# A change to a kernel

A Trainium2 kernel in Tile. Each change is traced through the code before it is run; then its result is given, and at the end why.

## The inputs

From the reference program:

~~~python
D_MODEL = 2048
BATCH = 1
SEQ = 512
DEPTH = 2
CTX_LEN = 256
GRID_W = 64
EPS = 1e-6
NEG = -1e30
N_MOD = 3
A_HEADS = 4
A_DK = 128
A_DV = 128
A_WIDTH = A_HEADS * A_DV
B_HEADS = 4
B_DH = 128
B_WIDTH = B_HEADS * B_DH
C_Q_HEADS = 8
C_KV_HEADS = 2
C_DH = 128
C_WIDTH = C_Q_HEADS * C_DH
MIX_WIDTH = A_WIDTH + B_WIDTH + C_WIDTH
CHUNK = 64
CONV_WIDTH = 3
ATTN_BLOCK = 128
WINDOW = 128
ROPE_BASE = 10000.0
ROPE_AXIS_DIM = C_DH // 2
PROJ_LAYOUT = (
    ('a_q', A_HEADS * A_DK), ('a_f_fwd', A_HEADS * A_DK), ('a_f_bwd', A_HEADS * A_DK),
    ('a_i', A_WIDTH), ('a_gate', A_WIDTH),
    ('b_q', B_WIDTH), ('b_k', B_WIDTH), ('b_v', B_WIDTH), ('b_o', B_WIDTH),
    ('b_gates', 4 * B_HEADS), ('b_z', B_WIDTH),
    ('c_q', C_WIDTH), ('c_k', C_KV_HEADS * C_DH), ('c_v', C_KV_HEADS * C_DH), ('c_z', C_WIDTH),
)
PROJ_WIDTH = 3 * A_HEADS * A_DK + 2 * A_WIDTH + 5 * B_WIDTH + 4 * B_HEADS + 2 * C_WIDTH + 2 * C_KV_HEADS * C_DH
_drawn_inputs = setup_inputs
def setup_inputs(seed: int = 0) -> dict:
    key = jax.random.key(seed)
    ks = jax.random.split(key, 16)
    nrm = jax.random.normal
    x = nrm(ks[0], (BATCH, SEQ, D_MODEL), jnp.float32)
    c = nrm(ks[1], (BATCH, D_MODEL), jnp.float32)
    ctx = nrm(ks[2], (BATCH, CTX_LEN, D_MODEL), jnp.float32)
    c_ctx = nrm(ks[3], (D_MODEL,), jnp.float32)
    w_mod = nrm(ks[4], (DEPTH, D_MODEL, N_MOD * D_MODEL), jnp.float32) * D_MODEL ** -0.5
    b_mod = 0.02 * nrm(ks[5], (DEPTH, N_MOD * D_MODEL), jnp.float32)
    g_pre = 1.0 + 0.05 * nrm(ks[6], (DEPTH, D_MODEL), jnp.float32)
    g_post = 1.0 + 0.05 * nrm(ks[7], (DEPTH, D_MODEL), jnp.float32)
    w_in = nrm(ks[8], (DEPTH, D_MODEL, PROJ_WIDTH), jnp.float32) * D_MODEL ** -0.5
    hgrn_lb_logits = nrm(ks[9], (DEPTH, 2 * A_HEADS * A_DK), jnp.float32)
    mlstm_conv_w = nrm(ks[10], (DEPTH, CONV_WIDTH, 2 * B_WIDTH), jnp.float32) * CONV_WIDTH ** -0.5
    i_bias = 0.1 * nrm(ks[11], (DEPTH, 2, 1, B_HEADS), jnp.float32)
    f_bias = 3.0 + 3.0 * jax.random.uniform(ks[12], (DEPTH, 2, 1, B_HEADS), jnp.float32)
    mlstm_gate_bias = jnp.concatenate([i_bias, f_bias], axis=2).reshape(DEPTH, 4 * B_HEADS)
    attn_sink = nrm(ks[13], (DEPTH, C_Q_HEADS), jnp.float32)
    w_out = nrm(ks[14], (DEPTH, MIX_WIDTH, D_MODEL), jnp.float32) * MIX_WIDTH ** -0.5
    return {'x': x, 'c': c, 'ctx': ctx, 'c_ctx': c_ctx, 'w_mod': w_mod, 'b_mod': b_mod,
            'g_pre': g_pre, 'g_post': g_post, 'w_in': w_in, 'hgrn_lb_logits': hgrn_lb_logits,
            'mlstm_conv_w': mlstm_conv_w, 'mlstm_gate_bias': mlstm_gate_bias,
            'attn_sink': attn_sink, 'w_out': w_out}
def setup_inputs(seed=0):
    import zlib
    import numpy as np
    out = dict(_drawn_inputs(seed))
    spreads = {}
    factors = {'hgrn_lb_logits': 4.815, 'attn_sink': 8.0}
    for name, (base, spread) in spreads.items():
        noise = np.random.default_rng([zlib.crc32(name.encode()), seed]).standard_normal(out[name].shape)
        drawn = base * np.exp(spread * noise) if base else spread * noise
        out[name] = jnp.asarray(drawn.astype(out[name].dtype))
    for name, factor in factors.items():
        out[name] = (out[name] * factor).astype(out[name].dtype)
    return out
~~~

## The kernel

This version passes the check below. Parts that the changes do not touch are left out, as marked.

~~~python
from contextlib import ExitStack
import numpy as np
import concourse.bass as bass
import concourse.tile as tile
from concourse import mybir
F32 = mybir.dt.float32
F32R = mybir.dt.float32r
I32 = mybir.dt.int32
AF = mybir.ActivationFunctionType
ALU = mybir.AluOpType
AX = mybir.AxisListType
P = 128
D = 2048
KT = 16
NL = 512
NC = 256
NT = NL + NC
XW = NL + 2 + NC
CO = NL + 2
DEPTH = 2
# ... lines 21 to 23 left out
COLP = [0, 128, 256, 384, CO, CO + 128]
COLN = [0, 128, 256, 384, 512, 640]
# ... lines 26 to 39 left out
NAMES = tile_names()
TIDX = {n: i for i, n in enumerate(NAMES)}
LAST_CTX = {"bg"} | {f"{p}{h}" for p in ("af", "ab", "ai", "bk", "bv") for h in range(4)} | {
    "ck0", "ck1", "cv0", "cv1"}
def emit(tc, I, out, cfg=None, dbg=None):
    nc = tc.nc
    cfg = cfg or {}
    layers = cfg.get("layers", DEPTH)
    only = cfg.get("only", None)
    ctx = ExitStack()
# ... lines 50 to 56 stand in the diff
    def sps(n, name):
        return psS.tile([P, 512], F32, tag="s", name=name)[:, 0:n]
    def dump(name, ap):
        if dbg is not None and name in dbg:
            nc.sync.dma_start(dbg[name], ap)
    def cload(name, shape):
        t = const.tile(shape, F32, name="c_" + name)
        nc.sync.dma_start(t, I[name])
        return t
    cc = cload("cc", [P, KT, 2])
# ... lines 67 to 69 left out
    sel = cload("sel", [P, 2])
    ident = cload("ident", [P, P])
    lbl = cload("lbl", [P, DEPTH, 8])
    convw = cload("convw", [P, DEPTH, 8, 3])
    gbias = cload("gbias", [P, DEPTH])
# ... lines 75 to 89 stand in the diff
    lb_mx = const.tile([P, 8], F32, name="lb_mx")
    lb_e = const.tile([P, 2, 8], F32, name="lb_e")
    def emit_lb():
        V.tensor_tensor(out=lb_mx, in0=lbl[:, 0], in1=lbl[:, 1], op=ALU.max)
        for j in range(2):
            V.tensor_tensor(out=lb_e[:, j], in0=lbl[:, j], in1=lb_mx, op=ALU.subtract)
        S.activation(out=lb_e, in_=lb_e, func=AF.Exp)
        V.tensor_tensor(out=lb_mx, in0=lb_e[:, 0], in1=lb_e[:, 1], op=ALU.add)
        V.reciprocal(out=lb_mx, in_=lb_mx)
        for j in range(2):
            V.tensor_tensor(out=lb_e[:, j], in0=lb_e[:, j], in1=lb_mx, op=ALU.mult)
        V.tensor_tensor(out=lbt[:, 0], in0=lb_e[:, 0], in1=lb_e[:, 1], op=ALU.add)
        V.tensor_tensor(out=lbt[:, 0], in0=lbt[:, 0], in1=lb_e[:, 0], op=ALU.subtract)
        V.tensor_scalar(out=lbt[:, 1], in0=lbt[:, 0], scalar1=-1.0, scalar2=1.0,
                        op0=ALU.mult, op1=ALU.add)
    def rsqrt_cols(pool, ss, n, mult, tag):
        r = pool.tile([P, 8], F32, tag=tag + "r", name=tag + "r")[:, 0:n]
# ... lines 107 to 121 stand in the diff
        ps = sps(n, "ssps")
        for j, c in enumerate(cols):
            T.matmul(ps[:, j:j + 1], acc[:, c:c + P], one, start=True, stop=True)
# ... lines 125 to 161 stand in the diff
            T.matmul(p2[:, 2 * j:2 * j + 2], mo[:, j * P:j * P + P], sel, start=True, stop=True)
        f0 = 4 * n
        V.tensor_tensor(out=modt[l][:, f0:f0 + 4, :], in0=p2.rearrange("p (a b) -> p a b", b=2),
                        in1=bmod[:, l, f0:f0 + 4].unsqueeze(2).to_broadcast([P, 4, 2]), op=ALU.add)
        k0 = 4 * (n % 4)
        ks = slice(k0, k0 + 4)
        if n < 4:
            S.copy(out=shh[l][:, ks], in_=modt[l][:, ks])
            V.tensor_tensor(out=shl[l][:, ks], in0=modt[l][:, ks], in1=shh[l][:, ks].bitcast(F32),
                            op=ALU.subtract)
        elif n < 8:
            V.scalar_tensor_tensor(out=gs[l][:, ks], in0=modt[l][:, f0:f0 + 4], scalar=1.0,
                                   in1=gpre[:, l, ks].unsqueeze(2).to_broadcast([P, 4, 2]),
                                   op0=ALU.add, op1=ALU.mult)
        else:
            V.tensor_tensor(out=gg[l][:, ks], in0=modt[l][:, f0:f0 + 4],
# ... lines 178 to 253 stand in the diff
            return up.tile([P, 776], F32, tag="z", name=name, bufs=2)
        def E_(name):
            return up.tile([P, 776], F32, tag="e", name=name, bufs=2)
        def small(tag, n, bufs=2):
            return up.tile([P, n], F32, tag=tag, name=tag, bufs=bufs)
# ... lines 259 to 269 stand in the diff
            for j, (c0, n) in enumerate(((0, NL), (CO, NC))):
                if j == 1 and is_lat(nm):
                    continue
                b = dst[:, NL + j:NL + j + 1]
                if extra is None:
                    V.tensor_scalar(out=dst[:, c0:c0 + n], in0=dst[:, c0:c0 + n], scalar1=b,
                                    scalar2=None, op0=ALU.add)
                else:
                    V.tensor_scalar(out=dst[:, c0:c0 + n], in0=dst[:, c0:c0 + n], scalar1=b,
                                    scalar2=extra, op0=ALU.add, op1=ALU.add)
            return dst
        def width(nm):
            return NL if is_lat(nm) else XW
        def silu_inplace(z, w, mul=None):
            e = E_("sg")
            S.activation(out=e[:, 0:w], in_=z[:, 0:w], func=AF.Sigmoid)
            if mul is None:
                V.tensor_tensor(out=z[:, 0:w], in0=z[:, 0:w], in1=e[:, 0:w], op=ALU.mult)
            else:
                V.scalar_tensor_tensor(out=z[:, 0:w], in0=z[:, 0:w], scalar=mul, in1=e[:, 0:w],
                                       op0=ALU.mult, op1=ALU.mult)
        def to_tokens(src, dst, chunks, width_=P):
# ... lines 292 to 300 left out
        OUTC = [0, 1, 2, 3] if last else ALLC
        nout = len(OUTC)
# ... lines 303 to 312 left out
        def token_norm(tok):
# ... lines 314 to 318 left out
            rs = rsqrt_cols(up, ss[:, 0:nout], nout, 1.0 / 128.0, "tn")
            t3 = tok[:, 0:nout * P].rearrange("p (c w) -> p c w", w=P)
            V.tensor_tensor(out=t3, in0=t3, in1=rs.unsqueeze(2).to_broadcast([P, nout, P]), op=ALU.mult)
        gT = up.tile([P, 2, 6, 4, 4], F32, name="gT")
# ... lines 323 to 335 stand in the diff
                for s0, d0, n in ((CO, 0, NC), (0, NC, NL)):
                    def rd(t, a):
                        x = t[a:a + 32, s0:s0 + n]
# ... lines 339 to 350 left out
            mp, dd, cr = small("gmp", 6, 1), small("gdd", 6, 1), small("gcr", 6, 1)
            V.memset(mp[:, 0:1], 0.0)
            V.tensor_copy(mp[:, 1:6], c3(M_)[:, 0:5, 127])
# ... lines 354 to 367 stand in the diff
                        x = t[r0:r0 + 32, s0:s0 + n]
                        return x[:, ::-1] if rev else x
                    V.tensor_copy(NB[r0:r0 + 32, d0:d0 + n], rd(B_))
                    for q, (src, fn, sc) in enumerate(((A_, AF.Copy, 1.0), (WI, AF.Exp, 1.0),
                                                       (WS, AF.Exp, 1.0), (M_, AF.Exp, -1.0))):
                        S.activation(out=PK[d][32 * q:32 * q + 32, d0:d0 + n], in_=rd(src), func=fn,
                                     scale=sc)
# ... lines 375 to 377 left out
            for d in range(2):
                for g in ((0, 1, 2, 3), (4, 5)):
                    n = len(g)
                    ps = sps(n * P, "gtps")
                    for j, c in enumerate(g):
                        T.transpose(ps[:, j * P:j * P + P], PK[d][:, c * P:c * P + P], ident)
                    V.tensor_copy(gT[:, d, g[0]:g[0] + n],
# ... lines 385 to 412 stand in the diff
                        for i in range(2):
                            for c in range(2):
                                o = i * 512 + slot * 64
                                t0 = i * P + 64 * c
                                T.matmul(lv[64 * c:64 * c + 64, o:o + 64],
# ... lines 418 to 429 stand in the diff
                        V.tensor_copy(v4(km, 0)[:, :, 0], v4(kf)[:, :, 0])
                        V.tensor_copy(v4(km, 0)[:, :, 1], v4(kb)[:, :, 1])
# ... lines 432 to 448 left out
                    for f_ in (ff, fb):
                        V.tensor_tensor(out=tot(f_, 0), in0=tot(f_, 0), in1=tot(f_, 1), op=ALU.mult)
# ... lines 451 to 457 stand in the diff
                            r = slice(64 * a, 64 * a + 64)
                            V.tensor_reduce(out=AT[r, c * P + 64 * a:c * P + 64 * a + 64],
# ... lines 460 to 464 left out
                for j, src in enumerate((kf, kb)):
                    for i in range(2):
                        o = (2 * j + i) * P
                        T.transpose(ps[:, o:o + P], src[:, c0 + i * P:c0 + i * P + P], ident)
                cn = chunks[0] * P
# ... lines 470 to 481 stand in the diff
                if prev is None:
                    V.tensor_copy(dst, ps)
# ... lines 484 to 508 left out
        def conv(z, dst, nm, i):
            segs = ((0, NL),) if is_lat(nm) else ((0, NL), (CO, NC))
# ... lines 511 to 520 left out
        def unit_b(h):
# ... lines 522 to 527 left out
            for nm, dst, i, mul in ((f"bq{h}", q, h, SCALE), (f"bk{h}", k, 4 + h, None)):
                z = evac(nm, proj(nm), Z("zb"))
                conv(z, dst, nm, i)
# ... lines 531 to 537 stand in the diff
                T.matmul(ps, k[:, COLP[c]:COLP[c] + P], q[:, COLP[c]:COLP[c] + P], start=True, stop=True)
                for d in range(2):
                    e = small("dexp", P, 3)
                    S.activation(out=e, in_=bb[d][:, cs], func=AF.Exp, bias=gT[:, d, c, 0, h:h + 1])
                    sg = 1 if d == 0 else -1
# ... lines 543 to 545 left out
            vt = U(2, "bvt")
            zv = evac(f"bv{h}", proj(f"bv{h}"), Z("zv"))
# ... lines 548 to 554 stand in the diff
                for d, order in enumerate((FWD, BWD)):
                    c = order[j]
                    cs = slice(c * P, c * P + P)
                    if c in OUTC:
# ... lines 559 to 562 left out
                        else:
                            p2 = sps(129, "nps2")
# ... lines 565 to 567 left out
                    if j < 5:
# ... lines 569 to 573 left out
                        cn = small(f"C{d}", 129)
# ... lines 575 to 582 left out
            for d in range(2):
                r = rd[:, 6 * d:6 * d + nout]
                den = n3[d][:, 0:nout, 128]
# ... lines 586 to 592 stand in the diff
                                op0=ALU.mult)
                V.scalar_tensor_tensor(out=hs[:, cs], in0=n3[1][:, c, 0:P], scalar=rd[:, 6 + c:7 + c],
# ... lines 595 to 598 left out
            for g in (OUTC[0:4], OUTC[4:6]):
# ... lines 600 to 603 left out
                for j, c in enumerate(g):
                    T.transpose(ps[:, j * P:j * P + P], o[:, COLP[c]:COLP[c] + P], ident)
                cs = slice(g[0] * P, g[0] * P + n)
# ... lines 607 to 616 stand in the diff
            V.tensor_tensor(out=z[:, 0:NL], in0=z[:, 0:NL], in1=cosT, op=ALU.mult)
            V.tensor_tensor(out=z[:, 0:NL], in0=z[:, 0:NL], in1=t[:, 0:NL], op=ALU.add)
        def attend(h, c, qc, kr, vt, loc, dst):
# ... lines 620 to 652 left out
            for j, c in enumerate(blocks):
                T.matmul(ps, vt[:, c * P:c * P + P], pt[:, j * P:j * P + P], start=(j == 0),
                         stop=(j == len(blocks) - 1))
# ... lines 656 to 664 stand in the diff
                t = U(2 + g, f"cvt{g}")
# ... lines 666 to 712 stand in the diff
            if mods:
                emit_mod(*mods.pop(0))
        for h in range(4):
            unit_b(h)
            if mods:
                emit_mod(*mods.pop(0))
# ... lines 719 to 790 stand in the diff
    inv = (np.float32(10000.0) ** (-np.arange(0, 64, 2, dtype=np.float32) / np.float32(64))).astype(np.float32)
    row = (t // 64).astype(np.float32)[:, None] * inv[None]
# ... lines 793 to 811 left out
def win_columns():
# ... lines 813 to 819 left out
    cols = []
    for nm in NAMES:
# ... lines 822 to 831 left out
def host_arrays(x, c, ctx, c_ctx, w_mod, b_mod, g_pre, g_post, w_in, hgrn_lb_logits, mlstm_conv_w,
                mlstm_gate_bias, attn_sink, w_out):
    f = lambda a: np.ascontiguousarray(np.asarray(a))
    a = {}
    xt, ct = np.asarray(x)[0].T, np.asarray(ctx)[0].T
# ... lines 837 to 857 stand in the diff
    a["convw"] = f(cw.transpose(3, 0, 2, 1))
    gb = np.asarray(mlstm_gate_bias)
# ... lines 860 to 864 left out
    sel = np.zeros((P, 2), np.float32)
# ... lines 866 to 873 left out
def kernel(**inputs):
# ... lines 875 to 878 left out
    I = {k: nc.dram_tensor(f"in_{k}", v.shape, mybir.dt.from_np(v.dtype), kind="ExternalInput").ap()
# ... lines 880 to 886 left out
~~~

## The check

Each version is built for the chip and then run in the instruction-level simulator with its race detector on. The run must end, and the outputs must be finite and agree with the reference within bounds. A version can fail by a data race, a semaphore race, a deadlock, NaN or inf, wrong values, a read of memory that it has not written, or a refusal by the build. The simulator fills memory that was never written with NaN and refuses most reads of bytes that still belong to an earlier tile. Tile gives a tile its slot at its first write; tiles of one tag take their slots in the order in which the code first writes them, while other ready work may be reordered; a deadlock over slots is found when the kernel is built. The race detector takes semaphore waits and drains, with what follows from them, as order. Queue order serves between TensorE's matmuls and transposes, except in the row-tile case below; on another engine it does not order a compute instruction's write after an earlier compute instruction's read, whatever the distance. It also counts as data races, when nothing orders them, two engines on one PSUM bank and 32-partition quadrant, reads included; two matmuls from different row tiles of one tiling mode into one bank and quadrant; and two Pool instructions in which different Q7 cores both read or both write the same 16 partitions, the cores being counted from each operand's start partition. A wait on an engine's compute instruction covers its earlier compute instructions. Most reads of SBUF or PSUM bytes last written under another tensor's name are refused, padding included.

## Change 1, to the kernel above

~~~diff
--- before.py
+++ after.py
@@ -50,7 +50,7 @@
     V, S, G, T = nc.vector, nc.scalar, nc.gpsimd, nc.tensor
     const = ctx.enter_context(tc.tile_pool(name="const", bufs=1))
     xp = ctx.enter_context(tc.tile_pool(name="xp", bufs=1))
-    wp = ctx.enter_context(tc.tile_pool(name="wp", bufs=2))
+    wp = ctx.enter_context(tc.tile_pool(name="wp", bufs=4))
     psP = ctx.enter_context(tc.tile_pool(name="psP", bufs=2, space=bass.MemoryType.PSUM))
     psW = ctx.enter_context(tc.tile_pool(name="psW", bufs=1, space=bass.MemoryType.PSUM))
     psS = ctx.enter_context(tc.tile_pool(name="psS", bufs=2, space=bass.MemoryType.PSUM))
@@ -75,15 +75,14 @@
     sink = cload("sink", [P, DEPTH, 8])
     amask = cload("amask", [P, 7, 64])
     cmask = cload("cmask", [P, 2, P])
-    cosT = cload("cosT", [P, NL])
-    sinT = cload("sinT", [P, NL])
     one = const.tile([P, 1], F32, name="one")
     V.memset(one, 1.0)
     rb = const.tile([P, XW], F32, name="rb")
     nsink = const.tile([P, DEPTH, 8], F32, name="nsink")
     V.tensor_scalar(out=nsink, in0=sink, scalar1=-1.0, scalar2=None, op0=ALU.mult)
-    x1d = tc.dram_tile([KT, P, NL], F32, name="x1d")
-    mixd = [tc.dram_tile([KT, P, NT], F32, name=f"mixd{l}") for l in range(DEPTH)]
+    nc.scalar.preload_act_table_set("sigmoid_and_others")
+    x1d = [tc.dram_tile([P, NL], F32, name=f"x1d{k}") for k in range(KT)]
+    mixd = [[tc.dram_tile([P, NT], F32, name=f"mixd{l}_{k}") for k in range(KT)] for l in range(DEPTH)]
     bbd = [tc.dram_tile([8, NT], F32, name=f"bbd{l}") for l in range(DEPTH)]
     crd = [tc.dram_tile([8, 6], F32, name=f"crd{l}") for l in range(DEPTH)]
     lbt = const.tile([P, 2, 8], F32, name="lbt")
@@ -107,15 +106,16 @@
         y = pool.tile([P, 8], F32, tag=tag + "y", name=tag + "y")[:, 0:n]
         t = pool.tile([P, 8], F32, tag=tag + "t", name=tag + "t")[:, 0:n]
         V.tensor_scalar(out=r, in0=ss, scalar1=mult, scalar2=EPS, op0=ALU.mult, op1=ALU.add)
+        h = pool.tile([P, 8], F32, tag=tag + "h", name=tag + "h")[:, 0:n]
+        V.tensor_scalar(out=h, in0=r, scalar1=-0.5, scalar2=None, op0=ALU.mult)
         V.tensor_scalar(out=y.bitcast(I32), in0=r.bitcast(I32), scalar1=1, scalar2=None,
                         op0=ALU.arith_shift_right)
         V.tensor_scalar(out=y.bitcast(I32), in0=y.bitcast(I32), scalar1=-1, scalar2=0x5F3759DF,
                         op0=ALU.mult, op1=ALU.add)
         for _ in range(3):
             V.tensor_tensor(out=t, in0=y, in1=y, op=ALU.mult)
-            V.tensor_tensor(out=t, in0=t, in1=r, op=ALU.mult)
-            V.tensor_scalar(out=t, in0=t, scalar1=-0.5, scalar2=1.5, op0=ALU.mult, op1=ALU.add)
-            V.tensor_tensor(out=y, in0=y, in1=t, op=ALU.mult)
+            V.tensor_tensor(out=t, in0=t, in1=h, op=ALU.mult)
+            V.scalar_tensor_tensor(out=y, in0=t, scalar=1.5, in1=y, op0=ALU.add, op1=ALU.mult)
         return y
     def token_rstd(pool, acc, cols, dst, dcols, tag):
         n = len(cols)
@@ -125,37 +125,32 @@
         ss = pool.tile([P, 8], F32, tag=tag + "s", name=tag + "s")
         V.tensor_copy(ss[:, 0:n], ps)
         y = rsqrt_cols(pool, ss[:, 0:n], n, 1.0 / D, tag)
-        w = psW.tile([P, 1024], F32, tag="w", name="rbps")
-        for j in range(n):
-            T.matmul(w[:, j * P:j * P + P], y[:, j:j + 1].to_broadcast([P, P]), ident,
-                     start=True, stop=True)
-        V.tensor_copy(dst[:, 0:NL], w[:, 0:NL])
-        if n > 4:
-            V.tensor_copy(dst[:, dcols:dcols + NC], w[:, NL:NL + NC])
-    scs = const.tile([P, KT, 32], F32, name="scs")
+        for d0, js in ((0, range(0, min(n, 4))), (dcols, range(4, n))):
+            if len(js):
+                w = sps(len(js) * P, "rbps")
+                for i, j in enumerate(js):
+                    T.matmul(w[:, i * P:i * P + P], y[:, j:j + 1].to_broadcast([P, P]), ident,
+                             start=True, stop=True)
+                V.tensor_copy(dst[:, d0:d0 + len(js) * P], w)
+    def stage(src, n=512, pri=False):
+        t = wp.tile([P, 512], F32, tag="st", name="st", bufs=5)
+        nc.sync.dma_start(t[:, 0:n], src)
+        return t
     modt = [const.tile([P, 48, 2], F32, name=f"modt{l}") for l in range(DEPTH)]
     gs = [const.tile([P, KT, 2], F32, name=f"gs{l}") for l in range(DEPTH)]
     gg = [const.tile([P, KT, 2], F32, name=f"gg{l}") for l in range(DEPTH)]
     shh = [const.tile([P, KT, 2], F32R, name=f"shh{l}") for l in range(DEPTH)]
     shl = [const.tile([P, KT, 2], F32R, name=f"shl{l}") for l in range(DEPTH)]
-    def emit_silu_c():
-        V.memset(scs, 0.0)
-        sg = const.tile([P, KT, 2], F32, name="sgc")
-        S.activation(out=sg, in_=cc, func=AF.Sigmoid)
-        V.tensor_tensor(out=scs[:, :, 0:2], in0=sg, in1=cc, op=ALU.mult)
+    sc2 = const.tile([P, KT, 2], F32, name="sc2")
+    scs = const.tile([P, 512], F32, name="scs")
     def emit_mod(l, n):
         ps = sps(512, "modps")
-        for q in range(4):
-            ws = []
-            for r in range(2):
-                raw = wp.tile([P, 2, 512], F32, tag="raw", name="wm", bufs=3)
-                nc.sync.dma_start(raw, I["wmod"][l, n, 2 * q + r])
-                ws.append(raw)
-            for j in range(4):
-                kt = 4 * q + j
-                T.matmul(ps[32 * j:32 * j + 32, :], scs[:, kt, :], ws[j // 2][:, j % 2, :],
-                         start=(q == 0), stop=(q == 3), tile_position=(0, 32 * j))
-        mo = wp.tile([P, 512], F32, tag="raw", name="mo", bufs=3)
+        for kt in range(KT):
+            w = stage(I["wmod"][l, n, kt])
+            j = kt % 4
+            T.matmul(ps[32 * j:32 * j + 32, :], scs[:, 32 * kt:32 * kt + 32], w,
+                     start=(kt < 4), stop=(kt >= KT - 4), tile_position=(0, 32 * j))
+        mo = wp.tile([P, 512], F32, tag="st", name="mo", bufs=5)
         S.copy(out=mo, in_=ps)
         p2 = sps(8, "modp2")
         for j in range(4):
@@ -178,76 +173,121 @@
                             in1=gpost[:, l, ks].unsqueeze(2).to_broadcast([P, 4, 2]), op=ALU.mult)
     xh = [None] * KT
     xl = [None] * KT
-    def load_half(src):
+    def load_w(src, split=True):
         with tc.high_priority():
-            raw = wp.tile([P, 8, P], F32, tag="raw", name="raw", bufs=3)
+            raw = wp.tile([P, 4, P], F32, tag="raw", name="raw", bufs=6)
             nc.sync.dma_start(raw, src)
-            hi = wp.tile([P, 8, P], F32R, tag="hi", name="hi")
-            lo = wp.tile([P, 8, P], F32R, tag="lo", name="lo")
+            if not split:
+                return raw
+            hi = wp.tile([P, 4, P], F32R, tag="hi", name="hi")
+            lo = wp.tile([P, 4, P], F32R, tag="lo", name="lo")
             S.copy(out=hi, in_=raw)
             V.tensor_tensor(out=lo, in0=raw, in1=hi.bitcast(F32), op=ALU.subtract)
         return hi, lo
     class Proj:
-        def __init__(self, src, segs):
+        def __init__(self, src, segs, wide=False):
             self.src, self.segs = src, segs
-            self.ps = psP.tile([P, 1024], F32, tag="p", name="pp")
-            self.w = {}
-        def load(self, hf):
-            self.w[hf] = load_half(self.src[hf])
+            if wide:
+                self.ps = psW.tile([P, 1024], F32, tag="w", name="pp")
+            else:
+                self.ps = psP.tile([P, 1024], F32, tag="p", name="pp")
+        def load(self, q):
+            self.w = load_w(self.src[q])
         def mm(self, kt):
-            hi, lo = self.w[kt // 8]
-            k = kt % 8
+            hi, lo = self.w
+            k = kt % 4
             prods = ((hi, xh), (hi, xl), (lo, xh))
             for i, (w, x) in enumerate(prods):
                 for x0, n, p0 in self.segs:
                     T.matmul(self.ps[:, p0:p0 + n], w[:, k, :], x[kt][:, x0:x0 + n],
                              start=(kt == 0 and i == 0), stop=(kt == KT - 1 and i == 2))
-    def run_proj(projs):
-        for hf in range(2):
+    def run_proj(projs, before=None):
+        for q in range(4):
+            if before is not None:
+                before(q)
             for p in projs:
-                p.load(hf)
-            for kt in range(8 * hf, 8 * hf + 8):
+                p.load(q)
+            for kt in range(4 * q, 4 * q + 4):
                 for p in projs:
                     p.mm(kt)
     SEG_ALL = ((0, NL, 0), (NL, XW - NL, NL))
+    SEG_EARLY = ((0, NL, 0), (CO, NC, CO))
     SEG_LAT = ((0, 256, 256), (256, 258, 512))
     SEG_OUT = ((0, NL, 0), (CO, NC, NL))
     SEG_OUTL = ((0, NL, 0),)
-    def split_x(l, kt, src, n_ctx):
+    def new_x(kt):
         xh[kt] = xp.tile([P, XW], F32R, tag=f"xh{kt}", name=f"xh{kt}")
         xl[kt] = xp.tile([P, XW], F32R, tag=f"xl{kt}", name=f"xl{kt}")
-        for j, (d0, s0, n) in enumerate(((0, 0, NL), (CO, NL, NC))):
-            S.activation(out=xh[kt][:, d0:d0 + n], in_=src[:, s0:s0 + n], func=AF.Copy,
-                         scale=gs[l][:, kt, j:j + 1])
-            V.scalar_tensor_tensor(out=xl[kt][:, d0:d0 + n], in0=src[:, s0:s0 + n],
-                                   scalar=gs[l][:, kt, j:j + 1],
-                                   in1=xh[kt][:, d0:d0 + n].bitcast(F32),
+    def split_part(kt, d0, n, src, scale=None):
+        h, lo = xh[kt][:, d0:d0 + n], xl[kt][:, d0:d0 + n]
+        if scale is None:
+            S.copy(out=h, in_=src)
+            V.tensor_tensor(out=lo, in0=src, in1=h.bitcast(F32), op=ALU.subtract)
+        else:
+            S.activation(out=h, in_=src, func=AF.Copy, scale=scale)
+            V.scalar_tensor_tensor(out=lo, in0=src, scalar=scale, in1=h.bitcast(F32),
                                    op0=ALU.mult, op1=ALU.subtract)
+    def put_shift(l, kt):
         V.tensor_copy(xh[kt][:, NL:CO], shh[l][:, kt, :].bitcast(F32))
         V.tensor_copy(xl[kt][:, NL:CO], shl[l][:, kt, :].bitcast(F32))
-    emit_silu_c()
-    V.memset(rb[:, NL:CO], 1.0)
-    with tc.tile_pool(name="pre", bufs=1) as pre:
-        xs = []
-        acc = pre.tile([P, NT], F32, name="acc")
-        for kt in range(KT):
-            x = pre.tile([P, NT], F32, name=f"xs{kt}")
-            nc.sync.dma_start(x, I["xin"][kt])
-            xs.append(x)
-            if kt == 0:
-                S.activation(out=acc, in_=x, func=AF.Square)
+    EARLY = ["bg", "aq0", "af0", "ab0", "ai0", "ag0"]
+    def emit_start(U, early_dst):
+        V.memset(rb[:, NL:CO], 1.0)
+        shs = U(11, "shs")
+        V.memset(scs[:, 0:512], 0.0)
+        V.memset(shs[:, 0:512], 0.0)
+        sg = const.tile([P, KT, 2], F32, name="sgc")
+        S.activation(out=sg, in_=cc, func=AF.Sigmoid)
+        V.tensor_tensor(out=sc2, in0=sg, in1=cc, op=ALU.mult)
+        V.tensor_copy(scs[:, 0:512].rearrange("p (k w) -> p k w", w=32)[:, :, 0:2], sc2)
+        acc = U(9, "acc")
+        emit_mod(0, 4)
+        def part(q):
+            if q < 3:
+                emit_mod(0, 5 + q)
+            for kt in range(4 * q, 4 * q + 4):
+                new_x(kt)
+                sq = U(7 + kt % 2, "sq")
+                for j, (s0, d0, n) in enumerate(((0, 0, NL), (NL, CO, NC))):
+                    x = stage(I["xin"][kt][:, s0:s0 + n], n)
+                    dst = acc if kt == 0 else sq
+                    S.activation(out=dst[:, s0:s0 + n], in_=x[:, 0:n], func=AF.Square)
+                    split_part(kt, d0, n, x[:, 0:n], gs[0][:, kt, j:j + 1])
+                if kt:
+                    V.tensor_tensor(out=acc[:, 0:NT], in0=acc[:, 0:NT], in1=sq[:, 0:NT], op=ALU.add)
+        ps = [Proj(I["win"][0, TIDX[nm]], SEG_EARLY, wide=(i == 2)) for i, nm in enumerate(EARLY[:3])]
+        run_proj(ps, part)
+        token_rstd(const, acc, COLN, rb, CO, "rs")
+        for i, nm in enumerate(EARLY):
+            if i < 3:
+                p = ps[i]
             else:
-                sq = pre.tile([P, NT], F32, tag="sq", name="sq", bufs=2)
-                S.activation(out=sq, in_=x, func=AF.Square)
-                V.tensor_tensor(out=acc, in0=acc, in1=sq, op=ALU.add)
-        for n in (4, 5, 6, 7, 0, 1, 2, 3):
+                p = Proj(I["win"][0, TIDX[nm]], SEG_EARLY)
+                run_proj([p])
+            for c0, n in ((0, NL), (CO, NC)):
+                V.tensor_tensor(out=early_dst[nm][:, c0:c0 + n], in0=p.ps[:, c0:c0 + n],
+                                in1=rb[:, c0:c0 + n], op=ALU.mult)
+        for n in range(4):
             emit_mod(0, n)
-        token_rstd(pre, acc, COLN, rb, CO, "rs0")
-        for kt in range(KT):
-            split_x(0, kt, xs[kt], True)
-    emit_lb()
+            for kt in range(4 * n, 4 * n + 4):
+                put_shift(0, kt)
+        V.tensor_copy(shs[:, 0:512].rearrange("p (k w) -> p k w", w=32)[:, :, 0:2], modt[0][:, 0:KT, :])
+        for nm in EARLY:
+            ps = sps(P, "shps")
+            for q in range(4):
+                raw = load_w(I["win"][0, TIDX[nm], q], split=False)
+                for j in range(4):
+                    kt = 4 * q + j
+                    T.matmul(ps[32 * j:32 * j + 32, :], shs[:, 32 * kt:32 * kt + 32], raw[:, j, :],
+                             start=(q == 0), stop=(q == 3), tile_position=(0, 32 * j))
+            so = wp.tile([P, 512], F32, tag="st", name="so", bufs=5)
+            S.copy(out=so[:, 0:P], in_=ps)
+            p2 = sps(2, "shp2")
+            T.matmul(p2, so[:, 0:P], sel, start=True, stop=True)
+            V.tensor_copy(early_dst[nm][:, NL:CO], p2)
     def run_units(l, last, up, mods):
         mods = list(mods)
+        early = {}
         def U(i, name):
             return up.tile([P, 776], F32, tag=f"u{i}", name=name)
         def Z(name):
@@ -259,11 +299,17 @@
         def is_lat(nm):
             return last and nm not in LAST_CTX
         def proj(nm):
+            if nm in early:
+                return None
+            if nm in ready:
+                return ready.pop(nm)
             p = Proj(I["win"][l, TIDX[nm]], SEG_LAT if is_lat(nm) else SEG_ALL)
             run_proj([p])
             return p
         def evac(nm, p, dst, extra=None):
-            if is_lat(nm):
+            if nm in early:
+                dst = early[nm]
+            elif is_lat(nm):
                 V.tensor_tensor(out=dst[:, 0:CO], in0=p.ps[:, 256:256 + CO], in1=rb[:, 0:CO], op=ALU.mult)
             else:
                 V.tensor_tensor(out=dst[:, 0:XW], in0=p.ps[:, 0:XW], in1=rb, op=ALU.mult)
@@ -323,13 +369,13 @@
         crb = up.tile([P, 48], F32, name="crb")
         def b_gates():
             p = proj("bg")
-            z = evac("bg", p, Z("zg"), extra=gbias[:, l:l + 1])
+            z = evac("bg", p, None if early else Z("zg"), extra=gbias[:, l:l + 1])
             L = E_("Lg")
             S.activation(out=L[:, 0:XW], in_=z[:, 0:XW], func=AF.Abs)
             S.activation(out=L[:, 0:XW], in_=L[:, 0:XW], func=AF.Exp, scale=-1.0)
             S.activation(out=L[:, 0:XW], in_=L[:, 0:XW], func=AF.Ln, bias=one)
-            Ji, Jf = U(13, "Ji"), U(12, "Jf")
-            F_, M_ = U(11, "Fg"), U(10, "Mg")
+            Ji, Jf = U(6, "Ji"), U(7, "Jf")
+            F_, M_ = U(8, "Fg"), U(9, "Mg")
             G.memset(Ji[:, 0:NT], 0.0)
             G.memset(Jf[:, 0:NT], 0.0)
             for r0, rev in ((0, False), (64, True)):
@@ -354,14 +400,14 @@
             V.tensor_tensor(out=dd, in0=c3(F_)[:, :, 127], in1=c3(M_)[:, :, 127], op=ALU.subtract)
             V.tensor_tensor(out=cr, in0=dd, in1=mp, op=ALU.add)
             S.activation(out=cr, in_=cr, func=AF.Exp)
-            A_, B_ = U(9, "Ag"), U(8, "Bg")
-            WI, WS = U(7, "WI"), U(6, "WS")
+            A_, B_ = U(11, "Ag"), Z("Bg")
+            WI, WS = E_("WI"), E_("WS")
             V.tensor_tensor(out=A_[:, 0:NT], in0=Ji[:, 0:NT], in1=F_[:, 0:NT], op=ALU.subtract)
             V.tensor_tensor(out=B_[:, 0:NT], in0=F_[:, 0:NT], in1=M_[:, 0:NT], op=ALU.subtract)
             V.tensor_tensor(out=c3(WI), in0=c3(B_), in1=mp.unsqueeze(2).to_broadcast([P, 6, P]), op=ALU.add)
             V.tensor_tensor(out=c3(WS), in0=c3(A_), in1=dd.unsqueeze(2).to_broadcast([P, 6, P]), op=ALU.add)
-            NB = U(13, "NB")
-            PK = [U(5, "PF"), U(12, "PB")]
+            NB = U(6, "NB")
+            PK = [U(7, "PF"), U(8, "PB")]
             for d, (r0, rev) in enumerate(((0, False), (64, True))):
                 for s0, d0, n in ((0, NL, NC), (NC, 0, NL)):
                     def rd(t):
@@ -385,28 +431,29 @@
                                   ps.rearrange("p (c q r) -> p c q r", q=4, r=32)[:, :, :, 0:4])
         def unit_a(h):
             qn, fn_, bn, vn, gn = f"aq{h}", f"af{h}", f"ab{h}", f"ai{h}", f"ag{h}"
-            q = evac(qn, proj(qn), U(0, "aq"))
+            E0 = h == 0 and bool(early)
+            q = evac(qn, proj(qn), None if E0 else U(0, "aq"))
             silu_inplace(q, width(qn))
-            ff, fb, kf, kb = U(1, "aff"), U(2, "afb"), U(3, "akf"), U(4, "akb")
+            ff, fb = (early[fn_], early[bn]) if E0 else (U(1, "aff"), U(2, "afb"))
+            kf, kb = U(3, "akf"), U(4, "akb")
             for d, (nm, f_, k_) in enumerate(((fn_, ff, kf), (bn, fb, kb))):
-                z = evac(nm, proj(nm), Z("zf"))
-                S.activation(out=f_[:, 0:XW], in_=z[:, 0:XW], func=AF.Sigmoid)
-                S.activation(out=k_[:, 0:XW], in_=z[:, 0:XW], func=AF.Sigmoid, scale=-1.0)
+                evac(nm, proj(nm), f_)
+                S.activation(out=k_[:, 0:XW], in_=f_[:, 0:XW], func=AF.Sigmoid, scale=-1.0)
+                S.activation(out=f_[:, 0:XW], in_=f_[:, 0:XW], func=AF.Sigmoid)
                 if l > 0:
                     i = 4 * d + h
                     V.tensor_scalar(out=f_[:, 0:XW], in0=f_[:, 0:XW], scalar1=lbt[:, 1, i:i + 1],
                                     scalar2=lbt[:, 0, i:i + 1], op0=ALU.mult, op1=ALU.add)
                     V.tensor_scalar(out=k_[:, 0:XW], in0=k_[:, 0:XW], scalar1=lbt[:, 1, i:i + 1],
                                     scalar2=None, op0=ALU.mult)
-            AT, Qf, Qb = U(6, "AT"), U(7, "Qf"), U(8, "Qb")
-            Ktf, Ktb = U(9, "Ktf"), U(10, "Ktb")
+            Qf, Qb = U(6, "Qf"), q
+            AT = U(7, "AT")
+            Ktf, Ktb = U(8, "Ktf"), U(9, "Ktb")
             for gi, (c0, chunks) in enumerate(((CO, (4, 5)), (0, (0, 1)), (256, (2, 3)))):
                 sc = chunks[0] in OUTC
                 g = slice(c0, c0 + 256)
                 if sc:
-                    V.tensor_tensor(out=Qf[:, g], in0=q[:, g], in1=ff[:, g], op=ALU.mult)
-                    V.tensor_tensor(out=Qb[:, g], in0=q[:, g], in1=fb[:, g], op=ALU.mult)
-                    ks = small("qk", 512, 3)[:, 0:256]
+                    ks = small("qk", 512)[:, 0:256]
                     V.tensor_tensor(out=ks, in0=kf[:, g], in1=kb[:, g], op=ALU.add)
                     lv = psW.tile([P, 1024], F32, tag="w", name="lv")
                     def score(slot, kk, qq, k0, q0):
@@ -418,12 +465,14 @@
                                          kk[:, k0 + t0:k0 + t0 + 64], qq[:, q0 + t0:q0 + t0 + 64],
                                          start=True, stop=True, tile_position=(0, 64 * c))
                     score(6, ks, q, 0, c0)
+                    V.tensor_tensor(out=Qf[:, g], in0=q[:, g], in1=ff[:, g], op=ALU.mult)
+                    V.tensor_tensor(out=Qb[:, g], in0=q[:, g], in1=fb[:, g], op=ALU.mult)
                 b = 1
                 while b <= 64:
                     def v4(t, o=c0):
                         return t[:, o:o + 256].rearrange("p (n two b) -> p n two b", two=2, b=b)
                     if sc and b < 64:
-                        qk = small("qk", 512, 3)
+                        qk = small("qk", 512)
                         qm, km = qk[:, 0:256], qk[:, 256:512]
                         V.tensor_copy(v4(qm, 0)[:, :, 1], v4(Qf)[:, :, 1])
                         V.tensor_copy(v4(qm, 0)[:, :, 0], v4(Qb)[:, :, 0])
@@ -451,7 +500,7 @@
                     b *= 2
                 if sc:
                     for i, c in enumerate(chunks):
-                        tm = small("qk", 512, 3)[:, 0:448]
+                        tm = small("qk", 512)[:, 0:448]
                         V.tensor_tensor(out=tm, in0=lv[:, i * 512:i * 512 + 448],
                                         in1=amask.rearrange("p l t -> p (l t)"), op=ALU.mult)
                         for a in range(2):
@@ -470,12 +519,12 @@
                 S.copy(out=Ktf[:, cn:cn + 256], in_=ps[:, 0:256])
                 S.copy(out=Ktb[:, cn:cn + 256], in_=ps[:, 256:512])
             vt = U(5, "avt")
-            zv = evac(vn, proj(vn), Z("zv"))
+            zv = evac(vn, proj(vn), None if E0 else Z("zv"))
             to_tokens(zv, vt, ALLC)
-            gt = evac(gn, proj(gn), U(11, "ag"))
+            gt = evac(gn, proj(gn), None if E0 else U(10, "ag"))
             silu_inplace(gt, width(gn))
-            Sf = U(13, "Sf")
-            yt = U(12, "yt")
+            Sf = U(11, "Sf")
+            yt = E_("yt")
             def upd(Kt, f_, c, prev, dst):
                 ps = sps(P, "sps")
                 T.matmul(ps, Kt[:, c * P:c * P + P], vt[:, c * P:c * P + P], start=True, stop=True)
@@ -531,7 +580,7 @@
                 silu_inplace(dst, width(nm), mul)
             kt = U(3, "bkt")
             to_tokens(k, kt, ALLC)
-            WT = [U(9, "WTf"), U(10, "WTb")]
+            WT = [U(8, "WTf"), U(9, "WTb")]
             for c in OUTC:
                 ps = sps(P, "stps")
                 cs = slice(c * P, c * P + P)
@@ -548,7 +597,7 @@
             vt3 = vt[:, 0:6 * 129].rearrange("p (c w) -> p c w", w=129)
             V.memset(vt3[:, :, 128:129], 1.0)
             to_tokens(zv, vt, ALLC, 129)
-            num = [U(11, "numf"), U(12, "numb")]
+            num = [U(10, "numf"), U(11, "numb")]
             n3 = [t[:, 0:6 * 129].rearrange("p (c w) -> p c w", w=129) for t in num]
             st = [None, None]
             for j in range(6):
@@ -586,7 +635,7 @@
                 V.scalar_tensor_tensor(out=r, in0=den, scalar=-1.0, in1=den, op0=ALU.mult, op1=ALU.max)
                 V.tensor_tensor(out=r, in0=r, in1=gT[:, d, 0:nout, 3, h], op=ALU.max)
                 V.reciprocal(out=r, in_=r)
-            hs = U(13, "hs")
+            hs = U(8, "hs")
             for c in OUTC:
                 cs = slice(c * P, c * P + P)
                 V.tensor_scalar(out=hs[:, cs], in0=n3[0][:, c, 0:P], scalar1=rd[:, c:c + 1], scalar2=None,
@@ -607,10 +656,10 @@
                 V.tensor_tensor(out=hs[:, cs], in0=ps, in1=hs[:, cs], op=ALU.mult)
             token_norm(hs)
             zn = f"bz{h}"
-            gt = evac(zn, proj(zn), U(8, "bz"))
+            gt = evac(zn, proj(zn), U(7, "bz"))
             silu_inplace(gt, width(zn))
             to_mixed(hs, gt, 4 + h)
-        def rope(z):
+        def rope(z, cosT, sinT):
             t = E_("rope")
             V.tensor_tensor(out=t[0:64, 0:NL], in0=z[64:P, 0:NL], in1=sinT[64:P], op=ALU.mult)
             V.tensor_tensor(out=t[64:P, 0:NL], in0=z[0:64, 0:NL], in1=sinT[0:64], op=ALU.mult)
@@ -656,9 +705,14 @@
             dst(ps)
         def unit_c():
             kr, vt = [], []
+            cs_ = U(6, "cosT")
+            sn_ = U(7, "sinT")
+            nc.sync.dma_start(cs_[:, 0:NL], I["cosT"])
+            nc.sync.dma_start(sn_[:, 0:NL], I["sinT"])
+            cosT, sinT = cs_[:, 0:NL], sn_[:, 0:NL]
             for g in range(2):
                 z = evac(f"ck{g}", proj(f"ck{g}"), U(g, f"ckr{g}"))
-                rope(z)
+                rope(z, cosT, sinT)
                 kr.append(z)
             for g in range(2):
                 z = evac(f"cv{g}", proj(f"cv{g}"), Z("zcv"))
@@ -666,47 +720,53 @@
                 to_tokens(z, t, ALLC)
                 vt.append(t)
             ys = {}
+            def put_mix(kt, m):
+                nc.sync.dma_start(mixd[l][kt][:, 0:NL], m[:, 0:NL])
+                if not last:
+                    nc.sync.dma_start(mixd[l][kt][:, NL:NT], m[:, CO:XW])
             def queries(h, gate):
                 nm = f"cq{h}"
                 g = h // 4
                 q = evac(nm, proj(nm), U(4 + h % 2, "cq"))
-                rope(q)
+                rope(q, cosT, sinT)
                 if gate:
-                    gt = evac(f"cz{h}", proj(f"cz{h}"), U(10 + h % 4, "cz"))
-                    silu_inplace(gt, width(f"cz{h}"))
-                    m = U(6 + h % 2, "cm")
+                    m = evac(f"cz{h}", proj(f"cz{h}"), U(10 + h % 2, "cz"))
+                    silu_inplace(m, width(f"cz{h}"))
                 else:
-                    m = ys[h] = U(10 + h % 4, "cy")
+                    m = ys[h] = U((10, 11, 0, 2)[h % 4], "cy")
                 for c in OUTC:
                     loc = []
                     if c < 4:
                         loc = [(b, {-1: 0, 0: None, 1: 1}[b - c]) for b in (c - 1, c, c + 1) if 0 <= b < 4]
                     def dst(ps, c=c):
-                        cn = slice(c * P, c * P + P)
+                        cn = slice(COLP[c], COLP[c] + P)
                         if gate:
-                            V.tensor_tensor(out=m[:, cn], in0=ps, in1=gt[:, COLP[c]:COLP[c] + P], op=ALU.mult)
+                            V.tensor_tensor(out=m[:, cn], in0=ps, in1=m[:, cn], op=ALU.mult)
                         else:
                             S.copy(out=m[:, cn], in_=ps)
                     attend(h, c, q[:, COLP[c]:COLP[c] + P], kr[g], vt[g], loc, dst)
                 if gate:
-                    nc.sync.dma_start(mixd[l][8 + h][:, 0:nout * P], m[:, 0:nout * P])
+                    put_mix(8 + h, m)
             for h in range(4):
                 queries(h, True)
-                if mods:
-                    emit_mod(*mods.pop(0))
             for h in range(4, 8):
                 queries(h, False)
-                if mods:
-                    emit_mod(*mods.pop(0))
             for h in range(4, 8):
                 nm = f"cz{h}"
-                gt = evac(nm, proj(nm), U(6 + h % 4, "cz"))
+                gt = evac(nm, proj(nm), U(4 + h % 2, "cz"))
                 silu_inplace(gt, width(nm))
                 y = ys[h]
-                V.tensor_tensor(out=y[:, 0:NL], in0=y[:, 0:NL], in1=gt[:, 0:NL], op=ALU.mult)
-                if not last:
-                    V.tensor_tensor(out=y[:, NL:NT], in0=y[:, NL:NT], in1=gt[:, CO:XW], op=ALU.mult)
-                nc.sync.dma_start(mixd[l][8 + h][:, 0:nout * P], y[:, 0:nout * P])
+                w = NL if last else XW
+                for c0, n in ((0, NL), (CO, NC)):
+                    if c0 < w:
+                        V.tensor_tensor(out=y[:, c0:c0 + n], in0=y[:, c0:c0 + n], in1=gt[:, c0:c0 + n],
+                                        op=ALU.mult)
+                put_mix(8 + h, y)
+        if l == 0:
+            early.update({"bg": Z("zg"), "aq0": U(0, "aq"), "af0": U(1, "aff"), "ab0": U(2, "afb"),
+                          "ai0": Z("zv"), "ag0": U(10, "ag")})
+            emit_start(U, early)
+            emit_lb()
         b_gates()
         for h in range(4):
             unit_a(h)
@@ -719,72 +779,76 @@
         unit_c()
         for m_ in mods:
             emit_mod(*m_)
+    ready = {}
     for l in range(layers):
         last = l == DEPTH - 1
         mods = ([(0, n) for n in (8, 9, 10, 11)] + [(1, n) for n in range(12)]) if l == 0 else []
         with tc.tile_pool(name=f"unit{l}", bufs=1, reuse_waits="tile") as up:
             run_units(l, last, up, mods)
         with tc.tile_pool(name=f"post{l}", bufs=1, reuse_waits="tile") as pp:
+            segs = SEG_OUTL if last else SEG_OUT
+            parts = ((0, 0, NL),) if last else ((0, 0, NL), (CO, NL, NC))
             W_ = NL if last else NT
             for kt in range(KT):
-                m = pp.tile([P, NT], F32, tag="stage", name="mst", bufs=2)[:, 0:W_]
-                nc.sync.dma_start(m, mixd[l][kt][:, 0:W_])
-                xh[kt] = xp.tile([P, XW], F32R, tag=f"xh{kt}", name=f"xh{kt}")
-                xl[kt] = xp.tile([P, XW], F32R, tag=f"xl{kt}", name=f"xl{kt}")
-                for d0, s0, n in ((0, 0, NL), (CO, NL, NC)):
-                    if s0 < W_:
-                        S.copy(out=xh[kt][:, d0:d0 + n], in_=m[:, s0:s0 + n])
-                        V.tensor_tensor(out=xl[kt][:, d0:d0 + n], in0=m[:, s0:s0 + n],
-                                        in1=xh[kt][:, d0:d0 + n].bitcast(F32), op=ALU.subtract)
-            segs = SEG_OUTL if last else SEG_OUT
+                new_x(kt)
+                for d0, s0, n in parts:
+                    split_part(kt, d0, n, stage(mixd[l][kt][:, s0:s0 + n], n)[:, 0:n])
             ys = [None] * KT
             acc = pp.tile([P, NT], F32, name="acc")[:, 0:W_]
             rby = pp.tile([P, NT], F32, name="rby")
-            groups = [[0, 1]] + [[j] for j in range(2, KT)]
-            for g in groups:
+            def square_sum(src, first):
+                if first:
+                    S.activation(out=acc, in_=src, func=AF.Square)
+                else:
+                    sq = pp.tile([P, NT], F32, tag="sq", name="sq", bufs=2)[:, 0:W_]
+                    S.activation(out=sq, in_=src, func=AF.Square)
+                    V.tensor_tensor(out=acc, in0=acc, in1=sq, op=ALU.add)
+            for g in [[0, 1]] + [[j] for j in range(2, KT)]:
                 pr = [Proj(I["wout"][l, j], segs) for j in g]
                 run_proj(pr)
                 for j, p in zip(g, pr):
                     ys[j] = pp.tile([P, NT], F32, name=f"y{j}")[:, 0:W_]
-                    S.copy(out=ys[j], in_=p.ps[:, 0:W_])
-                    if j == 0:
-                        S.activation(out=acc, in_=ys[j], func=AF.Square)
-                    else:
-                        sq = pp.tile([P, NT], F32, tag="sq", name="sq", bufs=1)[:, 0:W_]
-                        S.activation(out=sq, in_=ys[j], func=AF.Square)
-                        V.tensor_tensor(out=acc, in0=acc, in1=sq, op=ALU.add)
-            token_rstd(pp, acc, COLN[0:W_ // P], rby, NL, "rsy")
-            dump(f"mix{l}", mixd[l])
+                    square_sum(p.ps[:, 0:W_], j == 0)
+                    for v, (d0, s0, n) in enumerate(parts):
+                        S.activation(out=ys[j][:, s0:s0 + n], in_=p.ps[:, s0:s0 + n], func=AF.Copy,
+                                     scale=gg[l][:, j, v:v + 1])
+            token_rstd(const, acc, COLN[0:W_ // P], rby, NL, "rs")
+            if dbg is not None and f"mix{l}" in dbg:
+                for kt in range(KT):
+                    nc.sync.dma_start(dbg[f"mix{l}"][kt], mixd[l][kt][:, 0:W_])
             cont = l + 1 < layers
-            if cont:
-                acc2 = pp.tile([P, NT], F32, name="acc2")
-            for kt in range(KT):
-                xr = pp.tile([P, NT], F32, tag="stage", name="xr", bufs=2)[:, 0:W_]
-                if l == 0:
-                    nc.sync.dma_start(xr, I["xin"][kt])
-                else:
-                    nc.sync.dma_start(xr, x1d[kt])
-                for j, (s0, n) in enumerate(((0, NL), (NL, NC))):
-                    if s0 < W_:
-                        V.scalar_tensor_tensor(out=ys[kt][:, s0:s0 + n], in0=ys[kt][:, s0:s0 + n],
-                                               scalar=gg[l][:, kt, j:j + 1], in1=rby[:, s0:s0 + n],
-                                               op0=ALU.mult, op1=ALU.mult)
-                V.tensor_tensor(out=ys[kt], in0=ys[kt], in1=xr, op=ALU.add)
-                if not cont:
-                    nc.sync.dma_start(out[kt], ys[kt][:, 0:NL])
-                    if layers == 1 and dbg is not None and "hctx" in dbg:
-                        nc.sync.dma_start(dbg["hctx"][kt], ys[kt][:, NL:NT])
-                else:
-                    nc.sync.dma_start(x1d[kt], ys[kt][:, 0:NL])
-                    split_x(l + 1, kt, ys[kt], True)
-                    if kt == 0:
-                        S.activation(out=acc2, in_=ys[kt], func=AF.Square)
-                    else:
-                        sq = pp.tile([P, NT], F32, tag="sq", name="sq", bufs=1)
-                        S.activation(out=sq, in_=ys[kt], func=AF.Square)
-                        G.tensor_tensor(out=acc2, in0=acc2, in1=sq, op=ALU.add)
-            if cont:
-                token_rstd(pp, acc2, COLN, rb, CO, "rs1")
+            def post(kt):
+                if cont:
+                    new_x(kt)
+                y = ys[kt]
+                V.tensor_tensor(out=y, in0=y, in1=rby[:, 0:W_], op=ALU.mult)
+                for v, (d0, s0, n) in enumerate(parts):
+                    xr = stage(I["xin"][kt][:, s0:s0 + n] if l == 0 else x1d[kt], n)
+                    eng = G if v == 0 else V
+                    eng.tensor_tensor(out=y[:, s0:s0 + n], in0=y[:, s0:s0 + n], in1=xr[:, 0:n], op=ALU.add)
+                    if cont:
+                        split_part(kt, d0, n, y[:, s0:s0 + n], gs[l + 1][:, kt, v:v + 1])
+                        if v == 0:
+                            nc.sync.dma_start(x1d[kt], y[:, 0:NL])
+                    elif v == 0:
+                        nc.sync.dma_start(out[kt], y[:, 0:NL])
+                    elif dbg is not None and "hctx" in dbg:
+                        nc.sync.dma_start(dbg["hctx"][kt], y[:, NL:NT])
+                if cont:
+                    put_shift(l + 1, kt)
+                    square_sum(y, kt == 0)
+            if not cont:
+                for kt in range(KT):
+                    post(kt)
+            else:
+                def before(q):
+                    for kt in range(4 * q, 4 * q + 4):
+                        post(kt)
+                lead = [(nm, Proj(I["win"][l + 1, TIDX[nm]], SEG_LAT if nm not in LAST_CTX else SEG_ALL, wide=(i == 2)))
+                        for i, nm in enumerate(("bg", "af0", "ab0"))]
+                run_proj([p for _, p in lead], before)
+                token_rstd(const, acc, COLN, rb, CO, "rs")
+                ready.update(lead)
     ctx.close()
 def rope_tables():
     t = np.arange(NL)
@@ -837,21 +901,21 @@
     a["xin"] = f(np.concatenate([xt, ct], axis=1).reshape(KT, P, NT))
     cc = np.stack([np.asarray(c)[0], np.asarray(c_ctx)], axis=1)
     a["cc"] = f(cc.reshape(KT, P, 2).transpose(1, 0, 2))
-    wm = np.asarray(w_mod).reshape(DEPTH, 8, 2, P, 12, 512)
-    a["wmod"] = f(wm.transpose(0, 4, 1, 3, 2, 5))
+    wm = np.asarray(w_mod).reshape(DEPTH, KT, P, 12, 512)
+    a["wmod"] = f(wm.transpose(0, 3, 1, 2, 4))
     a["bmod"] = f(np.asarray(b_mod).reshape(DEPTH, 48, P).transpose(2, 0, 1))
     a["gpre"] = f(np.asarray(g_pre).reshape(DEPTH, KT, P).transpose(2, 0, 1))
     a["gpost"] = f(np.asarray(g_post).reshape(DEPTH, KT, P).transpose(2, 0, 1))
     cols = win_columns()
     nt = len(NAMES)
     wi = np.asarray(w_in)
-    w = np.zeros((DEPTH, nt, 2, P, 8, P), wi.dtype)
-    wr = wi.reshape(DEPTH, 2, 8, P, wi.shape[2])
+    w = np.zeros((DEPTH, nt, KT, P, P), wi.dtype)
+    wr = wi.reshape(DEPTH, KT, P, wi.shape[2])
     for i in range(nt):
         ok = cols[i] >= 0
-        w[:, i][..., ok] = wr[..., cols[i][ok]].transpose(0, 1, 3, 2, 4)
-    a["win"] = w
-    wo = np.asarray(w_out).reshape(DEPTH, 2, 8, P, KT, P)
+        w[:, i][..., ok] = wr[..., cols[i][ok]]
+    a["win"] = np.ascontiguousarray(w.reshape(DEPTH, nt, 4, 4, P, P).transpose(0, 1, 2, 4, 3, 5))
+    wo = np.asarray(w_out).reshape(DEPTH, 4, 4, P, KT, P)
     a["wout"] = f(wo.transpose(0, 4, 1, 3, 2, 5))
     a["lbl"] = f(np.asarray(hgrn_lb_logits).reshape(DEPTH, 8, P).transpose(2, 0, 1))
     cw = np.asarray(mlstm_conv_w).reshape(DEPTH, 3, 8, P)
~~~

### Trace

**Step 1. Hunks in order.**
- `wp` default `bufs` 2→4.
- `cosT`/`sinT` leave `const`; an activation-table preload is added; `x1d` and `mixd` become lists of per-`kt` DRAM tiles.
- `rsqrt_cols`: new tile `h`, two operations per trip fused.
- `token_rstd`: broadcasts through `sps` instead of `psW`; new `stage`, tag `st`, 5 slots; `scs` becomes [P,512].
- `emit_mod`: 16 staged weights; `mo` in `st`.
- Weights come in quarters: `raw` 6, `hi` 4, `lo` 4 slots of [P,4,P].
- New `emit_start`: six early projections at layer 0, shifts added later through `shs`.
- `proj`/`evac` consult `early` and `ready`.
- `b_gates`, `unit_a`, `unit_b`, `unit_c`: tags renumbered, several in-place results.
- Post phase: squares and gating from PSUM, residual interleaved with three leading projections of layer 1.
- Host: `wmod`, `win`, `wout` re-laid.

**Step 2. Arithmetic and host layouts.**
With `h = -0.5*r`, the trip gives `y = (y*y*h + 1.5)*y`, the same Newton step.
`wmod` becomes [D,12,KT,P,512]; `I["wmod"][l,n,kt]` is [P,512], matching `stage`.
`win` becomes [D,nt,4,P,4,P], so `src[q]` is [P,4,P] and `raw[:, j]` is kt=4q+j. `wout` transposed by (0,4,1,3,2,5) gives the same form. Shapes agree.

**Step 3. `emit_mod`.**
kt=0..3 go to partitions 0, 32, 64, 96 with `start`; kt=4 returns to partition 0 without it; kt=12..15 stop. Does one start clear another group? The Trainium skill's PSUM page states that a `first_mm` clears the bank only in the quadrants written, and each j has its own quadrant. All use row tile 0. `scs` is zeroed, then columns 0:2 of each 32 are filled before use, so all 128 output rows are defined.

**Step 4. Early splitting.**
`emit_mod(0,4)` writes `gs[0]` for kt 0..3. `part(0)` emits n=5, then splits kt 0..3; `part(1)` emits n=6 and uses n=5's result; `part(3)` emits none and uses n=7's. Each `gs` precedes its reader.
At kt=0 both halves go to `acc` (0:512, 512:768); its `sq` tile is never written or read. At kt=7, `sq` is u8 and the add covers 0:768. At kt=15 the same. `token_rstd` reads up to 640+128=768.

**Step 5. Are xh columns 512:514 read before being written?**
`SEG_EARLY` reads 0:512 and 514:770 only, and writes PSUM 514:770 inside the second bank. Evacuation reads exactly those ranges. `put_shift(0, kt)` fills 512:514 before any `SEG_ALL` projection.
Destinations receive 512:514 from `p2`, which is `so` transposed times `sel`: the sum over quadrants of the unscaled shift. `evac` then adds `dst[:, NL+j]` over each range, which matches the former path where `rb[:, NL:CO]` is 1. `silu_inplace` over 770 columns therefore finds all columns written.

**Step 6. PSUM slots.**
Do three simultaneous projections fit? bg and aq0 take the two `psP` slots, af0 the `psW` tile; modulation uses `psS`, holding at most `modps` and `modp2`. For i=3 the new `psP` tile needs bg's slot, whose evacuation at i=0 comes earlier.
In the post phase, lead bg and af0 hold `psP`, ab0 holds `psW`. Layer 1 evacuates bg first, freeing a slot for aq0; ab0 is evacuated before `lv` is first written. No circle appears.
In `token_rstd`, `ssps` is copied out and each `rbps` drained in turn, so two `psS` slots suffice; four matmuls fill 512 columns, then two fill 256; with n=4 the second range is empty.

**Step 7. SBUF slots.**
`hi`/`lo`: three projections hold three of four. `raw` is freed by its split, or by the shift matmuls.
`st`: each staged tile dies at its readers, while `mo` or `so` occupies one slot.
Tag z: zg then zv are first written in that order; `Bg` is third and needs zg, whose printed use is the gate preparation before it. zv remains until `to_tokens`. Tag e: Lg, WI, WS; WS replaces Lg. Some intermediate reads are left out and are not guessed at.
u6..u9: NB replaces Ji after `A_` reads it; PF replaces Jf; PB replaces F_ after `A_`, `B_`, `dd`. u11 holds shs, Ag, then Sf. Early u0, u1, u2, u10 are not reused by printed `b_gates` lines.

**Step 8. In-place values.**
`Qb = q`: does the score see a changed q? `score(6, ks, q, 0, c0)` precedes `Qf = q*ff` and then `Qb = q*fb`; Tile tracks the write after the read. `k_` is computed from `f_` before `f_` is overwritten. `qk` with two slots: ks dies at its score, each level's tile at its own.
`hs` on u8 follows WTf's last matmul; `bz` on u7 replaces an operand whose lines are left out.

**Step 9. `unit_c`.**
cosT/sinT live in u6/u7, loaded before the first rope. Ungated heads 4..7 use u10, u11, u0, u2. Head 6 overwrites `kr[0]`, head 7 `vt[0]`, but g=1 reads u1 and u3. Later gates use u4/u5, after the queries. Columns 512:514 of `m` may be unwritten; `put_mix` skips them. In the last layer 514<512 is false, so no context access occurs.

**Step 10. Post.**
`square_sum` reads raw PSUM before gating, as the norm needs; multiplying by `rby` later commutes with `gg`. `acc` is overwritten only after `token_rstd` read it. Pool's operands in `eng.tensor_tensor` are all SBUF: legal. `before(q)` supplies kt 4q..4q+3 ahead of their matmuls, and q=3 completes `acc` ahead of rb's update. Sixteen modulations remain covered: eight in units, eight in the tail loop.

**Step 11. Space while post is open, in bytes, 32-byte rounding.**
xp 32·3104=99328; wp 12288+8192+8192+10240=38912; post 20·3072=61440; const about 12096, taking the unprinted loads as the three modulation constants. Total 211776 against 208 KiB=212992. The earlier version sums to 211744 by the same count. The unit phase shrinks: −6208 for two u tags, −2048 qk, −4096 cos/sin, +10240 wp, and about 160 of small tiles. The Trainium skill gives this limit only approximately.

**Step 12. Forecast.**
No printed line yields a fault. The riskiest new access is the split write of the early destinations, closed by `V.tensor_copy(early_dst[nm][:, NL:CO], p2)`. Remaining doubts are the preload call, the narrow space margin and unprinted tag uses. The version should pass.

Verdict before the run: it passes the check (chance of passing: 77 in 100).

### Result

The version passed the check.

## Why change 1 passed

A near version deadlocked:

~~~text
DeadlockException: Deadlock detected!
Tile Ag_1916 (needed by I-1920, InstTensorTensor from kernel.py::405) is waiting for a slot of tag 'u10' of pool 'unit0' (bufs=1); all of that tag's slots are held by ag_182.
Tile PB_1926 (needed by I-1943, InstActivation from kernel.py::419) is waiting for a slot of tag 'u8' of pool 'unit0' (bufs=1); all of that tag's slots are held by Fg_1889.
Tile NB_1924 (needed by I-1927, InstTensorCopy from kernel.py::416) is waiting for a slot of tag 'u6' of pool 'unit0' (bufs=1); all of that tag's slots are held by Ji_1887.
[cut]
~~~

From that version to this one:

~~~diff
--- before.py
+++ after.py
@@ -401,5 +401,5 @@
             V.tensor_tensor(out=cr, in0=dd, in1=mp, op=ALU.add)
             S.activation(out=cr, in_=cr, func=AF.Exp)
-            A_, B_ = U(10, "Ag"), Z("Bg")
+            A_, B_ = U(11, "Ag"), Z("Bg")
             WI, WS = E_("WI"), E_("WS")
             V.tensor_tensor(out=A_[:, 0:NT], in0=Ji[:, 0:NT], in1=F_[:, 0:NT], op=ALU.subtract)
~~~

The easiest place to break is the single-slot `u` tags shared between the early layer-0 results and `b_gates`. `early` puts `ag0` in `U(10, "ag")`, and that tile must live until `unit_a(0)` reaches `silu_inplace(gt, width(gn))`, which stands after `b_gates()`. The line that keeps it right is `A_, B_ = U(11, "Ag"), Z("Bg")`: the printed earlier holder of u11 in that pool is `shs`, last read by the early shift matmuls.

The near version wrote `U(10, "Ag")`. Its message names the pair: `Ag_1916` waits for `u10`, held by `ag_182`. The printed code closes a likely circle. `WS` reads `A_`; `silu_inplace` then takes `E_("sg")` from the two-slot tag of `WI` and `WS`, and tiles of one tag are first written in code order. So the gate cannot be finished before `Ag` exists, and `Ag` cannot exist before the gate is released. The `NB` and `PB` waits follow: `Ji` and `Fg` are operands of the `A_` subtraction that cannot run.

The deciding rule, first-write slot order within a tag, is given with the check. The message is cut, so the rest of the circle is not shown.

On a chip. No chip run of this version is shown, and a pass in the simulator leaves that open.

The trace in hindsight. The forecast was right. Step 7 decided it: "u11 holds shs, Ag, then Sf", with u10 left to the early gate. It did not spell out the circle through tag e that a reuse of u10 closes.

Step 11 is false at "about 160 of small tiles": the additions are five `rs` tiles (160 bytes), `sc2` (128) and `tnh` (32), 320 in all; the unit phase still shrinks, by 1792. Its 211776 and 211744 recount correctly.

Steps 7 and 8 rest partly on left-out reads; step 11 guesses three unprinted constants. The result settles the preload call, the space margin and those tag uses for the simulator.

To carry over. When results are produced early into single-slot tags, list each early tile's last reader and check that no tile written between takes its tag, following other tags' first-write order for a circle.
